# A change to a kernel

A Trainium2 kernel in raw Bass. Each change is traced through the code before it is run; then its result is given, and at the end why.

## The inputs

From the reference program:

~~~python
D_MODEL = 2048
BATCH = 1
SEQ = 256
DEPTH = 1
CHUNK = 64
MIX_WIDTH = D_MODEL
GLA_HEADS = 4
GLA_DV = MIX_WIDTH // 2 // GLA_HEADS
GLA_DK = GLA_DV // 2
GLA_GATE_RANK = 16
GLA_TAU = 16.0
RET_HEADS = 4
RET_DV = MIX_WIDTH // 2 // RET_HEADS
RET_DK = RET_DV
ROPE_BASE = 10000.0
PEER_HEADS = 8
PEER_NKEYS = 128
PEER_N = PEER_NKEYS * PEER_NKEYS
PEER_QDIM = 256
PEER_TOPK = 16
PEER_TOKEN_BLOCK = 128
LN_EPS = 1e-5
DEEPNORM_ALPHA = (2 * DEPTH) ** 0.25
DEEPNORM_BETA = (8 * DEPTH) ** -0.25
PROJ_SIZES = (GLA_HEADS * GLA_DK, GLA_HEADS * GLA_DK, GLA_HEADS * GLA_DV, GLA_HEADS * GLA_DV, GLA_GATE_RANK,
              RET_HEADS * RET_DK, RET_HEADS * RET_DK, RET_HEADS * RET_DV, RET_HEADS * RET_DV)
PROJ_COLS = sum(PROJ_SIZES)
VALUE_SLOTS = (2, 7)
kernel_name = "hybrid_gla_retention_peer_block"
_drawn_inputs = setup_inputs
def setup_inputs(seed: int = 0) -> dict:
    key = jax.random.key(seed)
    ks = jax.random.split(key, 16)
    f32 = jnp.float32
    def nrm(k, shape, scale):
        return jax.random.normal(k, shape, f32) * scale
    col_scale = jnp.concatenate([jnp.full((n,), DEEPNORM_BETA if i in VALUE_SLOTS else 1.0, f32)
                                 for i, n in enumerate(PROJ_SIZES)])
    return {
        "x": nrm(ks[0], (BATCH, SEQ, D_MODEL), 1.0),
        "w_in": nrm(ks[1], (DEPTH, D_MODEL, PROJ_COLS), D_MODEL ** -0.5) * col_scale,
        "w_gla_gate_up": nrm(ks[2], (DEPTH, GLA_GATE_RANK, GLA_HEADS * GLA_DK), GLA_GATE_RANK ** -0.5),
        "b_gla_gate": nrm(ks[3], (DEPTH, GLA_HEADS * GLA_DK), 0.1),
        "gla_norm_g": 1.0 + nrm(ks[4], (DEPTH, GLA_HEADS * GLA_DV), 0.02),
        "ret_norm_g": 1.0 + nrm(ks[5], (DEPTH, RET_HEADS * RET_DV), 0.02),
        "w_out": nrm(ks[6], (DEPTH, MIX_WIDTH, D_MODEL), MIX_WIDTH ** -0.5 * DEEPNORM_BETA),
        "ln1_g": 1.0 + nrm(ks[7], (DEPTH, D_MODEL), 0.02),
        "ln1_b": nrm(ks[8], (DEPTH, D_MODEL), 0.02),
        "w_peer_q": nrm(ks[9], (DEPTH, D_MODEL, PEER_HEADS * PEER_QDIM), D_MODEL ** -0.5),
        "peer_subkeys": nrm(ks[10], (DEPTH, PEER_HEADS, 2, PEER_NKEYS, PEER_QDIM // 2), (PEER_QDIM // 2) ** -0.5),
        "peer_u": nrm(ks[11], (DEPTH, PEER_N, D_MODEL), D_MODEL ** -0.5),
        "peer_v": nrm(ks[12], (DEPTH, PEER_N, D_MODEL), DEEPNORM_BETA),
        "ln2_g": 1.0 + nrm(ks[13], (DEPTH, D_MODEL), 0.02),
        "ln2_b": nrm(ks[14], (DEPTH, D_MODEL), 0.02),
    }
def setup_inputs(seed=0):
    import zlib
    import numpy as np
    out = dict(_drawn_inputs(seed))
    spreads = {}
    factors = {'gla_norm_g': 3.24, 'ret_norm_g': 3.302, 'ln2_g': 2.781, 'ln2_b': 2.788}
    for name, (base, spread) in spreads.items():
        noise = np.random.default_rng([zlib.crc32(name.encode()), seed]).standard_normal(out[name].shape)
        drawn = base * np.exp(spread * noise) if base else spread * noise
        out[name] = jnp.asarray(drawn.astype(out[name].dtype))
    for name, factor in factors.items():
        out[name] = (out[name] * factor).astype(out[name].dtype)
    return out
~~~

## The kernel

This version passes the check below. Parts that the changes do not touch are left out, as marked.

~~~python
import numpy as np
from contextlib import ExitStack
import concourse.bass as bass
from concourse import mybir
F32 = mybir.dt.float32
F32R = mybir.dt.float32r
U32 = mybir.dt.uint32
ALU = mybir.AluOpType
ACT = mybir.ActivationFunctionType
AX = mybir.AxisListType
P = 128
T, D = 256, 2048
TT, KT = T // P, D // P
CH = 64
NCH = T // CH
GH, GDK, GDV = 4, 128, 256
RH, RDK, RDV = 4, 256, 256
RANK = 16
PH, NK, TOPK = 8, 128, 16
COL = 512
EPS = 1e-5
ALPHA = 2 ** 0.25
LOW = -3.0e38
GQ, GV, GLR = 0, 1024, 3072
RQ, RV = GLR + RANK, GLR + RANK + 2048
U_PICK, U_TURN, U_SPREAD = 25, 51, 64
FAR = 768
S_CHUNK, S_FIRST = (5, 4), 2
S_PAIR = sum(S_CHUNK)
S_SLOTS = S_CHUNK[0]
S_PAIRS = P // S_PAIR
LN2_TURN = P // 4 - 1
UR = 6
U_UNROLL = 72
U_TWO = 48
A_END, V_END, B_END, O_END, Q_END = 6, 10, 14, 18, 22
STEPS = 8
VRING = 8
LEAD = 3
RING, HI_RING = 8, 4
LEVELS = 6
LOG_GAMMA = np.log(1.0 - 2.0 ** (-5.0 - np.arange(RH, dtype=np.float32))).astype(np.float32)
KEEP = {"ident": P, "iota": P}
MIX = {"cos": T, "sin": T, "scan": T, "masks": (LEVELS + 1) * P, "decay": 3 * RH * P}
# ... lines 45 to 65 left out
def build(nc, x, w_in, w_up, b_gate, gla_g, ret_g, w_out, ln1_g, ln1_b, w_q, subkeys, peer_u, peer_v,
          ln2_g, ln2_b, keep_c, mix_c, out):
    ctx = ExitStack()
    with ctx:
        sem = lambda name: ctx.enter_context(nc.semaphore(name))
        base = -(-nc.sbuf_base // 64) * 64
        K = 1024
        def at(name, off, shape, dt=F32):
            return nc.alloc_sbuf_tensor_at(name, shape, dt, offset=base + off)
        BIG, HT, WRK, CST = 0, 128 * K, 160 * K, 200 * K
# ... lines 76 to 132 left out
        HALF = D // 2
# ... lines 134 to 145 left out
        sp_w = at("sp_w", CST + 6144, [P, P])
        sp_rows = at("sp_rows", HT + 16 * K, [P, S_SLOTS, FAR])
        far_sum = at("far_sum", WRK + 32 * K, [P, FAR])
        ln2g_sb = at("ln2g_sb", WRK + 32 * K, [P, D])
        ln2b_sb = at("ln2b_sb", BIG, [P, D])
        h1_dram = nc.dram_tensor("h1_dram", [T, D], F32, kind="Internal").ap()
        NEAR = P * (P // 2) * P
        act_dram = nc.dram_tensor("act_dram", [2 * NEAR, 1], F32, kind="Internal").ap()
        act_near = act_dram[0:NEAR].rearrange("(j n) o -> j (n o)", j=P)
        act_far = act_dram[NEAR:2 * NEAR].rearrange("(i j t) o -> i j (t o)", j=P, t=P)
        at_dram = nc.dram_tensor("at_dram", [P, 2 * P], U32, kind="Internal").ap()
        gate_dram = nc.dram_tensor("gate_dram", [P, P], F32, kind="Internal").ap()
        def cols(tensor, table, name):
            off = 0
            for k, n in table.items():
                if k == name:
                    return tensor[:, off:off + n]
                off += n
# ... lines 164 to 175 left out
        LOW_ROW = 32
        STACK = LOW_ROW + RANK
        wup_sb = wup[0:STACK, :]
        glrT = at("glrT", CST + 4608, [P, T])
        ps = ctx.enter_context(nc.psum_tensor("ps", [P, 8, 512], F32))
        def bank(i, n=1):
            return ps[:, i:i + n, :].rearrange("p a b -> p (a b)")
# ... lines 183 to 185 left out
        def tile_w(half, il):
            return act_w[:, half, :, bass.ds(il, 1), :].rearrange("p q o t -> p q (o t)")
        def by_four(row):
            return row.rearrange("p (q t) -> p q t", t=4)
        def u_bank(i):
            return bank((0, 1, 7)[i % 3])
        def slot(j, f):
            return (4 * j + f) % UR
# ... lines 194 to 222 left out
        act_in = [sem(f"act_in{s}") for s in range(2)]
        row_in = [sem(f"row_in{s}") for s in range(S_SLOTS)]
        row_added, far_added = sem("row_added"), sem("far_added")
        last_in, y_done, y_pool, out_done = sem("last_in"), sem("y_done"), sem("y_pool"), sem("out_done")
        v_late, late_hi, late_lo, mlo_done, bank_read, gain_ps, shift_ps, shift_done, n_done = (sem(n) for n in ("v_late", "late_hi", "late_lo", "mlo_done", "bank_read", "gain_ps", "shift_ps", "shift_done", "n_done"))
# ... lines 228 to 233 left out
        def raw_count(g):
            return 16 * (g + 1) if not isinstance(g, int) or g < O_END else 16 * O_END + 64 * (g + 1 - O_END)
        def used(g, k=STEPS - 1):
            return RING + STEPS * g + k + 1
        def freed(g):
            return g + 1 if g < A_END - 2 else g + 1 - (A_END - 2)
# ... lines 240 to 242 left out
            def load_step(g, k, w, col):
                sp.wait_ge(step_free, STEPS * g + k + 1)
                sp.dma_start(raw[:, k, :].rearrange("p (k n) -> p k n", k=2), w_rows(w, k)[:, :, bass.ds(col, COL)]).then_inc(raw_in[k], 16)
            def load(g, w, col):
                for k in range(STEPS):
                    load_step(g, k, w, col)
# ... lines 249 to 307 left out
            def load_u(i, s):
                for q in range(4):
                    sp.dma_start(u_raw[s][32 * q:32 * q + 32, :].rearrange("p (b d) -> p b d", b=4),
                                 u_rows[bass.ds(i, 1), q].rearrange("i l b d -> l (i b) d")).then_inc(u_in[s], 16)
# ... lines 312 to 323 left out
            def far_store(n, s):
                sp.wait_ge(far_done, n + 1)
                sp.dma_start(act_far[bass.ds(n, 1)].rearrange("i j t -> (i j) t"), far_act[:, s, :]).then_inc(far_out[s], 16)
# ... lines 327 to 336 left out
            def load_v(i, s, freed=None):
                for h in range(2):
                    if freed is not None:
                        sp.wait_ge(v_free, freed + 2 * s + h + 1)
                    sp.dma_start(v_raw[:, 2 * s + h, :], v_rows[bass.ds(i, 1), :, half_row(h)].rearrange("i j d -> j (i d)")).then_inc(v_in[s], 16)
# ... lines 342 to 353 left out
            def beside(n):
                if n < 4:
                    sp.dma_start(v_late_raw[:, n, :], v_rows[P - 2 + n // 2][:, half_row(n % 2)]).then_inc(v_late, 16)
                elif n < 8:
                    a, c = n // 2 - 2, half_row(n % 2)
                    sp.dma_start(h1_again[:, a, c], h1_dram[a * P:(a + 1) * P, c]).then_inc(h1_in, 16)
                else:
                    sp.dma_start(ln2b_sb[:, half_row(n - 8)], ln2_b[0:1, half_row(n - 8)].to_broadcast([P, HALF])).then_inc(last_in, 16)
# ... lines 362 to 375 left out
            def store(a, b, done, n):
                c = slice(b * COL, (b + 1) * COL)
                sp.wait_ge(done, n)
                sp.dma_start(out[0, a * P:(a + 1) * P, c], h1_again[:, a, c]).then_inc(out_done, 16)
# ... lines 380 to 387 left out
        def act_turn(act, use, c):
            act.wait_ge(tr_done, use * 8 + c + 1)
            act.activation(xT_hi[:, 2 * c:2 * c + 2, :].rearrange("p a b -> p (a b)"), bank(4 + c % 4), ACT.Copy).then_inc(tr_hi, 1)
        def act_scaled_turn(act, c):
            act.wait_ge(tr_done, 16 + c + 1)
            for k in range(2):
                z, kt = bank(4 + c % 4)[:, k * T:(k + 1) * T], 2 * c + k
                act.activation(z, z, ACT.Identity, bias=ln_rows[:, 1, kt:kt + 1], scale=ln_rows[:, 0, kt:kt + 1])
            act.drain()
            act.activation(xT_hi[:, 2 * c:2 * c + 2, :].rearrange("p a b -> p (a b)"), bank(4 + c % 4), ACT.Copy).then_inc(tr_hi, 1)
        @block.scalar
        def _(act):
            def hi_steps(g, ks):
                for k in ks:
                    act.wait_ge(raw_in[k], raw_count(g))
                    act.wait_ge(step_free, used(g, k - HI_RING))
                    act.activation(w_hi[:, k % HI_RING, :], raw[:, k, :], ACT.Copy).then_inc(hi_done, 1)
            def evac_n(g, dst, tile):
                act.wait_ge(step_free, used(g))
                act.activation(dst[:, tile:tile + 4, :], bank(2 * (g % 2), 2).rearrange("p (a b) -> p a b", a=4), ACT.Copy).then_inc(acc_free, 1)
            def evac_t(g):
                act.wait_ge(step_free, used(g))
                act.activation(proj_v[:, :, (g - A_END) * COL:(g - A_END + 1) * COL], ps[:, 2 * (g % 2):2 * (g % 2) + 2, :], ACT.Copy).then_inc(acc_free, 1)
            def gate(g):
                act.wait_ge(step_free, used(g))
                if g > V_END:
                    act.wait_ge(acc_free, freed(g + 1))
                act.activation(sig[:], ps[:, 2 * (g % 2):2 * (g % 2) + 2, :], ACT.Sigmoid).then_inc(sig_done, 1)
            def level_exp(l):
                act.wait_ge(lvl_diff, l + 1)
                act.activation(lvl_e[:], lvl_e[:], ACT.Abs)
                act.drain()
                if l == 0:
                    act.wait_ge(lvl_free, 1)
                act.activation(lvl_x, lvl_e[:].rearrange("p h t -> p (h t)"), ACT.Exp, scale=-1.0).then_inc(lvl_exp, 1)
            def later_turns(g, use, lead=LEAD):
                for k in range(4, STEPS):
                    hi_steps(g, (k,))
                    act_turn(act, use, k - 4 + lead)
                for c in range(4 + lead, 8):
                    act_turn(act, use, c)
# ... lines 429 to 497 left out
            def evac_scores(n):
                if n == 0:
                    act.wait_ge(h1_made, TT)
                act.wait_ge(score_mm, n + 1)
                act.activation(scores[:, :, 4 * n:4 * n + 4, :].rearrange("p a r k -> p a (r k)"), ps[:, 4 + 2 * (n % 2):6 + 2 * (n % 2), :], ACT.Copy).then_inc(score_sb, 1)
# ... lines 503 to 510 left out
            def u_high(ii, j, fs):
                for f in fs:
                    act.wait_ge(ut_done, ii * 24 + 4 * j + f + 1)
                    act.activation(u_hi[:, slot(j, f), :], u_t[:, slot(j, f), :], ACT.Copy).then_inc(uhi_done, 1)
            def cross(ii, j, late):
                act.wait_ge(uparts_free, ii * 24 + 4 * j + UR + 4)
                act.activation(cross_sb[late][:], u_bank(j)[:, T:2 * T], ACT.Copy).then_inc(cross_done, 1)
            def gelu(ii, j, far):
                act.wait_ge(u_sum, ii * 6 + j + 1)
                z = u_bank(j)[:, 0:T]
                if far:
                    if not isinstance(ii, int) or ii * 6 + j >= P // 2 + 2:
                        act.wait_ge(far_out[j % 2], 16 * (ii * 3 + j // 2 - P // 4))
                    act.activation(far_act[:, j % 2, :], z[:, P:T], ACT.Gelu).then_inc(far_done, 1)
                act.activation(u_bank(j)[:, T:2 * T] if far else tile_w(0, ii * 6 + j), z if far else by_four(z), ACT.Gelu).then_inc(gelu_done, 1)
            def u_tile(ii, j, late=0, far=False):
                u_high(ii, j, (0, 1))
                cross(ii, j - 2, late)
                u_high(ii, j, (2, 3))
                gelu(ii, j - 2, far)
            def ones(n):
                act.activation(act_w[:, 1, 4 * n:4 * n + 4].rearrange("p q (a i) t -> p (q a) (i t)", i=P // 4), iota.unsqueeze(1).to_broadcast([P, 8, P]),
                               ACT.Copy, bias=1.0, scale=0.0).then_inc(ones_done, 1)
# ... lines 534 to 577 left out
            def v_first(s):
                act.wait_ge(v_in[s], 32)
                act.wait_ge(uparts_free, UR + 4 * (P - 1) + 2 * s + 1)
                act.activation(v_hi[:, 2 * s, :], v_raw[:, 2 * s, :], ACT.Copy).then_inc(v_hi_done, 1)
                act.wait_ge(spread_free, P - U_SPREAD)
                act.activation(by_four(m_hi[:, s, :]), tile_w(0, s), ACT.Copy).then_inc(m_hi_done, 1)
                if s:
                    cross(P // 6, 1, 1)
                    gelu(P // 6, 1, True)
                act.wait_ge(uparts_free, UR + 4 * (P - 1) + 2 * s + 2)
                act.activation(v_hi[:, 2 * s + 1, :], v_raw[:, 2 * s + 1, :], ACT.Copy).then_inc(v_hi_done, 1)
            def m_high(dst, i, half, done):
                act.activation(by_four(dst), tile_w(half, i - P // 2 * half), ACT.Copy).then_inc(done, 1)
            def v_high(ii, s, half):
                act.wait_ge(v_in[s], ii * 32 + 32)
                act.wait_ge(v_free, ii * 8 + 2 * s + 5)
                act.activation(v_hi[:, 2 * (s % 2), :], v_raw[:, 2 * s, :], ACT.Copy).then_inc(v_hi_done, 1)
                act.wait_ge(v_free, ii * 8 + 2 * s + 6)
                m_high(m_hi[:, s % 2, :], ii * 4 + s, half, m_hi_done)
                act.activation(v_hi[:, 2 * (s % 2) + 1, :], v_raw[:, 2 * s + 1, :], ACT.Copy).then_inc(v_hi_done, 1)
            def v_high_late(t):
                act.wait_ge(v_late, 64)
                for h in range(2):
                    act.activation(v_hi_late[:, 2 * t + h, :], v_late_raw[:, 2 * t + h, :], ACT.Copy).then_inc(late_hi, 1)
                m_high(m_hi4[:, 2 + t, :], P - 2 + t, 1, late_hi)
# ... lines 603 to 624 left out
            def last_scaled(a, b, n):
                act.wait_ge(shift_done, n)
                act.activation(h1_again[:, a, b * COL:(b + 1) * COL], h1_again[:, a, b * COL:(b + 1) * COL], ACT.Identity,
                               bias=shift[:, a:a + 1], scale=rstd[:, a:a + 1]).then_inc(n_done, 1)
# ... lines 629 to 638 left out
        def stat_block(dve, y, c):
            for a in range(TT):
                dve.bn_stats(stat6[:, 4 * a + c, :], y[:, a, c * COL:(c + 1) * COL])
        def norm_apply(dve, o, gain, shift, a, done):
            dve.scalar_tensor_tensor(o, o, mv[:, a, 0:1], gain, ALU.subtract, ALU.mult)
            dve.drain()
            dve.scalar_tensor_tensor(o, o, rstd[:, a:a + 1], shift, ALU.mult, ALU.add).then_inc(done, 1)
        def part(row, f0, n):
            return row.rearrange("p (q f l) -> p q f l", q=4, f=KT)[:, :, f0:f0 + n, :]
        def turn_lo(dve, use, c):
            dve.wait_ge(tr_hi, use * 8 + c + 1)
            sl = slice(2 * c, 2 * c + 2)
            dve.tensor_tensor(xT_lo[:, sl, :].rearrange("p a b -> p (a b)"), bank(4 + c % 4),
                              xT_hi[:, sl, :].rearrange("p a b -> p (a b)").bitcast(F32), ALU.subtract).then_inc(tr_lo, 1)
        @block.vector
        def _(dve):
            def w_low(k, done):
                dve.tensor_tensor(w_lo[:, k, 0:COL], raw[:, k, 0:COL], w_hi[:, k, 0:COL].bitcast(F32), ALU.subtract).then_inc(done, 1)
# ... lines 657 to 748 left out
            def head_stats(h):
                for a in range(TT):
                    dve.bn_stats(stat6[:, a * 8 + h, :], both_heads(h % 4)[:, a, :])
            def head_moments(first):
                dve.drain()
                for a in range(TT):
                    for h in range(first, first + 4):
                        n = a * 8 + h
                        dve.bn_aggr(mv[:, n, :], stat6[:, n:n + 1, :])
                dve.drain()
# ... lines 759 to 815 left out
            def y_last(a):
                g, c = O_END - 1, slice(3 * COL, 4 * COL)
                ins = dve.scalar_tensor_tensor(y_sb[:, a, c], x_again[:, a, c], float(ALPHA), ps[:, 2 * (g % 2) + a, :], ALU.mult, ALU.add)
                if a:
                    ins.then_inc(acc_free, 1)
                dve.drain()
                dve.bn_stats(stat6[:, 4 * a + 3, :], y_sb[:, a, c])
                dve.drain()
                dve.bn_aggr(mv[:, a, :], stat6[:, 4 * a:4 * a + 4, :])
                dve.drain()
                dve.tensor_scalar(var16[:, a:a + 1], mv[:, a:a + 1, 1], EPS, None, ALU.add).then_inc(ln_stat, 1)
            in_perm = lambda row, f0, n: row.rearrange("p (f q l) -> p q f l", f=KT, q=4)[:, :, f0:f0 + n, :]
            def ln1_block(f0, n, a):
                dve.wait_ge(ln_rstd, 1 + a)
                dve.tensor_scalar(in_perm(n_perm[:, a, :], f0, n), part(y_sb[:, a, :], f0, n), mv[:, a, 0:1], rstd[:, a:a + 1],
                                  ALU.subtract, ALU.mult).then_inc(n_block, 1)
# ... lines 832 to 847 left out
                turn_lo(dve, 2, c)
            dve.wait_ge(ln1_rows_in, 64)
            for a in range(TT):
                dve.tensor_tensor(part(h1_rows[:, a, :], 0, KT), in_perm(n_perm[:, a, :], 0, KT), part(ln1g_sb[:], 0, KT), ALU.mult)
            dve.drain()
            for a in range(TT):
                dve.tensor_tensor(h1_rows[:, a, :], h1_rows[:, a, :], ln1b_sb[:], ALU.add).then_inc(h1_made, 1)
            def u_quarter(ii, j, f, three=False):
                s = j % 3 if three else j % 2
                if f == 0:
                    if three:
                        before = 2 * (ii - 1) + j // 3 + 3 * (s < 2)
                    elif isinstance(ii, int) and ii == 0:
                        before = j // 2
                    else:
                        before = (ii - U_TWO // 6) * 3 + j // 2 + 3 + (U_TWO - 6) // 3
                    dve.wait_ge(u_in[s], before * 64 + 64)
                dve.wait_ge(uparts_free, ii * 24 + 4 * j + f + 1)
                dve.transpose(u_t[:, slot(j, f), :].rearrange("p (f b l) -> p b f l", f=4, b=4),
                              u_raw[s][:].rearrange("p (b f l) -> p b f l", b=4, l=32)[:, :, 4 * f:4 * f + 4, :]).then_inc(ut_done, 1)
            def route_best(stage, part):
                a, rows = part // 4, range(4 * (part % 4), 4 * (part % 4) + 4)
                sums = range(2 * part, 2 * part + 2)
                dve.drain()
                if stage == 0:
                    dve.wait_ge(score_sb, part % 4 + 1)
                    for r in rows:
                        dve.max(vals[:, a, r, 0:8], scores[:, a, r, :])
                elif stage == 1:
                    for r in rows:
                        dve.max_index(idx_u[:, a, r, 0:8], vals[:, a, r, 0:8], scores[:, a, r, :])
                        dve.match_replace(scores[:, a, r, :], vals[:, a, r, 0:8], scores[:, a, r, :], LOW)
                elif stage == 2:
                    for r in rows:
                        dve.max(vals[:, a, r, 8:16], scores[:, a, r, :])
                elif stage == 3:
                    v = vals[:, a].rearrange("p (h s) k -> p h s k", s=2)
                    for r in rows:
                        dve.max_index(idx_u[:, a, r, 8:16], vals[:, a, r, 8:16], scores[:, a, r, :])
                    dve.drain()
                    for n in sums:
                        h = n % PH
                        dve.tensor_tensor(cand[:, n, :].rearrange("p (a b) -> p a b", a=TOPK),
                                          v[:, h, 0, :].unsqueeze(2).to_broadcast([P, TOPK, TOPK]),
                                          v[:, h, 1, :].unsqueeze(1).to_broadcast([P, TOPK, TOPK]), ALU.add)
                elif stage == 4:
                    for n in sums:
                        dve.max(tops[:, n, 0:8], cand[:, n, :])
                elif stage == 5:
                    for n in sums:
                        dve.max_index(sel_u[:, n, 0:8], tops[:, n, 0:8], cand[:, n, :])
                        dve.match_replace(cand[:, n, :], tops[:, n, 0:8], cand[:, n, :], LOW)
                elif stage == 6:
                    for n in sums:
                        dve.max(tops[:, n, 8:16], cand[:, n, :])
                else:
                    for n in sums:
                        dve.max_index(sel_u[:, n, 8:16], tops[:, n, 8:16], cand[:, n, :])
            def route_split():
                dve.drain()
                dve.tensor_copy(gmax[:], tops[:, :, 0])
                dve.tensor_copy(idx_f[:].rearrange("p a h s k -> p (a h s k)"), idx_u[:].rearrange("p a r k -> p (a r k)"))
                dve.tensor_scalar(sel_ab[:, 0], sel_u[:], 4, None, ALU.logical_shift_right)
                dve.tensor_scalar(sel_ab[:, 1], sel_u[:], 15, None, ALU.bitwise_and)
                dve.drain()
                dve.tensor_tensor(tops[:], tops[:], gmax[:].unsqueeze(2).to_broadcast([P, TT * PH, TOPK]), ALU.subtract).then_inc(soft_d, 1)
                dve.tensor_copy(sel_f[:], sel_ab[:])
            def route_pick(s, a, stage, part):
                h0 = 4 * part
                p4 = pick.rearrange("p (h k) a -> p h k a", h=4)
                dve.drain()
                if stage == 0:
                    dve.wait_ge(iota_done, 1)
                    dve.tensor_tensor(pick, iota_ps[:, 0:TOPK].unsqueeze(1).to_broadcast([P, 4 * TOPK, TOPK]),
                                      sel_f[:, s, a * PH + h0:a * PH + h0 + 4].rearrange("p n k -> p (n k)").unsqueeze(2).to_broadcast([P, 4 * TOPK, TOPK]),
                                      ALU.is_equal)
                elif stage == 1:
                    dve.tensor_tensor(p4, p4, idx_f[:, a, h0:h0 + 4, s, :].unsqueeze(2).to_broadcast([P, 4, TOPK, TOPK]), ALU.mult)
                else:
                    dve.tensor_reduce(ijg[:, s, a, h0 * TOPK:(h0 + 4) * TOPK], pick, AX.X, ALU.add).then_inc(ijg_done, 1)
            def route_gates():
                dve.wait_ge(soft_e, 1)
                dve.drain()
                dve.tensor_reduce(gmax[:], tops[:], AX.X, ALU.add)
                dve.drain()
                dve.reciprocal(rstd[:], gmax[:])
                dve.drain()
                dve.tensor_tensor(ijg[:, 2].rearrange("p a (h k) -> p (a h) k", k=TOPK), tops[:],
                                  rstd[:].unsqueeze(2).to_broadcast([P, TT * PH, TOPK]), ALU.mult).then_inc(ijg_done, 1)
            dve.wait_ge(h1_out, 16)
            for m in range(2):
                for stage in range(8):
                    for a in range(TT):
                        route_best(stage, 4 * a + m)
            def u_add(ii, j, late=0):
                dve.wait_ge(cross_done, ii * 6 + j + 1)
                z = u_bank(j)[:, 0:T]
                dve.tensor_tensor(z, z, cross_sb[late][:], ALU.add).then_inc(u_sum, 1)
            for i in range(U_TURN // 6 * 6):
                for f in range(4):
                    u_quarter(i // 6, i % 6, f, three=6 <= i < U_TWO)
                    if i > 1 and f == 2:
                        u_add(i // 6, i % 6 - 2)
                    if i < 24 and i % 3 < 2 and f % 2:
                        n = i // 3 * 2 + i % 3
                        route_best(n % 8, 4 * (f // 2) + 2 + n // 8)
                    elif U_PICK <= i and f == 1:
                        n = i - U_PICK
                        route_pick(n // 12, n // 6 % 2, n % 3, n // 3 % 2)
                if i == 24:
                    route_split()
                elif i == 30:
                    route_gates()
            route_pick(1, 1, 2, 1)
            def place_picks():
                i, j = ijg[:, 0, 1, :], ijg[:, 1, 1, :]
                near, far, later = (pick_tmp[:, n, :] for n in range(3))
                dve.wait_ge(tok_in, 16)
                dve.drain()
                dve.tensor_scalar(near, j, float(P * P // 2), tok[:, 1:2], ALU.mult, ALU.add)
                dve.tensor_scalar(far, i, float(P * P), tok[:, 0:1], ALU.mult, ALU.add)
                dve.tensor_scalar(later, i, float(P // 2), None, ALU.is_ge)
                dve.drain()
                dve.scalar_tensor_tensor(near, i, 4.0, near, ALU.mult, ALU.add)
                dve.scalar_tensor_tensor(far, j, float(P), far, ALU.mult, ALU.add)
                dve.scalar_tensor_tensor(pick_at[:, 1, :], i, float(P), j, ALU.mult, ALU.add)
                dve.drain()
                dve.tensor_tensor(far, far, near, ALU.subtract)
                dve.drain()
                dve.tensor_tensor(far, far, later, ALU.mult)
                dve.drain()
                dve.tensor_tensor(pick_at[:, 0, :], far, near, ALU.add).then_inc(picks_done, 1)
            place_picks()
            with dve.Fori(U_TURN // 6, U_SPREAD // 6) as ii:
                for j in range(6):
                    for f in range(4):
                        u_quarter(ii, j, f)
                        if f == 2:
                            u_add(ii, j - 2, 1)
            for i in range(U_SPREAD // 6 * 6, U_SPREAD):
                for f in range(4):
                    u_quarter(i // 6, i % 6, f)
                    if f == 2:
                        u_add(i // 6, i % 6 - 2, 1)
            def hot_rows(q):
                if not isinstance(q, int) or q:
                    dve.wait_ge(spread_mm, q)
                dve.tensor_tensor(hot_j[:], iota.unsqueeze(1).to_broadcast([P, 4, P]),
                                  bank(4)[:, bass.ds(T + q * 4, 4)].unsqueeze(2).to_broadcast([P, 4, P]), ALU.is_equal)
            def hot_cols(q):
                for k in range(4):
                    t = bass.ds(q * 4 + k, 1)
                    ins = dve.tensor_scalar(hot_i[:, k, :], iota_ps, pick_i[:, t], bank(5)[:, t], ALU.is_equal, ALU.mult)
                ins.then_inc(hot_done, 1)
            def spread(q, r):
                dve.drain()
                dve.wait_ge(spread_mm, q + 1)
                g4 = act_w[:, :, bass.ds(q, 1)].rearrange("p h q i t -> p h (q i) t")
                dve.tensor_tensor(g4, g4, bank(2 + r).rearrange("p (t h i) -> p h i t", t=4, h=2), ALU.mult).then_inc(spread_free, 1)
            def weigh(ii, j):
                i = ii * 6 + j
                dve.drain()
                dve.wait_ge(gelu_done, i + 1)
                w = tile_w(1, i - P // 2)
                dve.tensor_tensor(w, w, by_four(u_bank(j)[:, T:2 * T]), ALU.mult).then_inc(gelu_free, 1)
            def u_spread_tile(ii, j, spreads=True, weighs=True):
                q = ii * 6 + j - U_SPREAD
                u_quarter(ii, j, 0)
                if spreads:
                    spread(q - 2, j % 2)
                u_quarter(ii, j, 1)
                if weighs:
                    weigh(ii, j - 3)
                u_quarter(ii, j, 2)
                u_add(ii, j - 2, 1)
                hot_rows(q)
                u_quarter(ii, j, 3)
                hot_cols(q)
            dve.wait_ge(ijg_sb, 1)
            for i in range(U_SPREAD, U_UNROLL):
                if i == U_SPREAD + 2:
                    dve.wait_ge(ones_done, 16)
                    dve.wait_ge(gelu_done, U_SPREAD)
                u_spread_tile(i // 6, i % 6, spreads=i > U_SPREAD + 1, weighs=i > U_SPREAD + 2)
            with dve.Fori(U_UNROLL // 6, 16) as ii:
                for j in range(6):
                    u_spread_tile(ii, j)
            dve.wait_ge(near_out, 64)
            with dve.Fori(16, P // 6) as ii:
                for j in range(6):
                    u_spread_tile(ii, j)
            for j in range(2):
                u_spread_tile(P // 6, j)
            weigh(P // 6, -1)
            spread(P - U_SPREAD - 2, 0)
            u_add(P // 6, 0, 1)
            spread(P - U_SPREAD - 1, 1)
            weigh(P // 6, 0)
            def row_add(n, j):
                c, k = j % S_SLOTS, n * S_PAIR + j
                dve.drain()
                dve.wait_ge(row_in[c], (n * 2 + j // S_SLOTS) * 16 + 16 if c < S_CHUNK[1] else n * 16 + 16)
                dve.scalar_tensor_tensor(far_sum[:], sp_rows[:, c, :], sp_w[:, slice(k, k + 1) if isinstance(n, int) else bass.ds(k, 1)], far_sum[:],
                                         ALU.mult, ALU.add).then_inc(row_added, 1)
            def weights(n, h, size):
                k = n * S_PAIR + h * S_CHUNK[0]
                k = slice(k, k + size) if isinstance(n, int) else bass.ds(k, size)
                dve.wait_ge(act_in[h], n * (16 * S_CHUNK[h]) + 16 * size)
                dve.tensor_tensor(sp_w[:, k], sp_w[:, k], sp_gate[:, k], ALU.mult)
            def m_low(ml, mh, i, half, done):
                dve.tensor_tensor(by_four(ml), tile_w(half, i - P // 2 * half), by_four(mh.bitcast(F32)), ALU.subtract).then_inc(done, 1)
            def v_low(ii, s, half, added=()):
                dve.wait_ge(v_hi_done, ii * 8 + 2 * s + 1)
                ins = dve.tensor_tensor(v_lo[:, 2 * s, :], v_raw[:, 2 * s, :], v_hi[:, 2 * (s % 2), :].bitcast(F32), ALU.subtract)
                if isinstance(ii, int) and ii == 0:
                    dve.wait_ge(m_hi_done, s + 1)
                    m_low(m_lo[:, s % 2, :], m_hi[:, s % 2, :], s, 0, v_lo_done)
                else:
                    ins.then_inc(v_lo_done, 1)
                for n, j in added:
                    row_add(n, j)
                dve.wait_ge(v_hi_done, ii * 8 + 2 * s + 2)
                dve.tensor_tensor(v_lo[:, 2 * s + 1, :], v_raw[:, 2 * s + 1, :], v_hi[:, 2 * (s % 2) + 1, :].bitcast(F32), ALU.subtract).then_inc(v_lo_done, 1)
            def v_low_late(t):
                dve.wait_ge(late_hi, 3 * t + 3)
                for h in range(2):
                    dve.tensor_tensor(v_late_lo[:, 2 * t + h, :], v_late_raw[:, 2 * t + h, :], v_hi_late[:, 2 * t + h, :].bitcast(F32), ALU.subtract)
                m_low(m_lo4[:, 2 + t, :], m_hi4[:, 2 + t, :], P - 2 + t, 1, late_lo)
            v_low(0, 0, 0)
            u_add(P // 6, 1, 1)
            weigh(P // 6, 1)
            for s in range(1, 4):
                v_low(0, s, 0)
            dve.memset(far_sum[:], 0.0)
            dve.wait_ge(gate_in, 16)
            for s in range(4):
                v_low(1, s, 0)
            def v_low_added(n, h, half):
                weights(n, h, S_CHUNK[h])
                for s in range(4):
                    v_low(S_FIRST + n * 2 + h, s, half, added=[(n, h * S_CHUNK[0] + c) for c in range(S_CHUNK[h]) if c * 4 // S_CHUNK[h] == s])
            for half in range(2):
                with dve.Fori(half * (S_PAIRS // 2), (half + 1) * (S_PAIRS // 2)) as n:
                    for h in range(2):
                        v_low_added(n, h, half)
            weights(S_PAIRS, 0, P - S_PAIRS * S_PAIR)
            for s in range(4):
                v_low(P // 4 - 2, s, 1, added=[(S_PAIRS, s)] if s < P - S_PAIRS * S_PAIR else ())
                if s == 1:
                    dve.wait_ge(h1_in, 64)
                    dve.drain()
                    far = h1_again[:, 1, D - FAR:]
                    dve.scalar_tensor_tensor(far, far, float(ALPHA), far_sum[:], ALU.mult, ALU.add).then_inc(far_added, 1)
                if s % 2 == 0:
                    v_low_late(s // 2)
            def low_end(h, s):
                dve.wait_ge(v_hi_done, 2 * (P - 4) + 2 * h + s + 1)
                return dve.tensor_tensor(v_lo[:, 2 * s + h, :], v_raw[:, 2 * s + h, :], v_hi_end[:, 2 * s + h, :].bitcast(F32), ALU.subtract)
            for s in range(2):
                low_end(0, s)
                dve.wait_ge(m_hi_done, P - 4 + s + 1)
                m_low(m_lo4[:, s, :], m_hi4[:, s, :], P - 4 + s, 1, v_lo_done)
            for s in range(2):
                low_end(1, s).then_inc(v_lo_done, 1)
            dve.wait_ge(last_in, 64)
            def last_bank(a, b):
                c = slice(b * COL, (b + 1) * COL)
                if (a, b) != (1, 3):
                    dve.wait_ge(sum_done, 4 * a + b + 1)
                    n = HALF - FAR if (a, b) == (1, 2) else COL
                    o = h1_again[:, a, b * COL:b * COL + n]
                    dve.scalar_tensor_tensor(o, o, float(ALPHA), bank(4 * a + b)[:, 0:n], ALU.mult, ALU.add).then_inc(bank_read, 1)
                dve.drain()
                dve.bn_stats(stat6[:, 4 * a + b, :], h1_again[:, a, c])
            def last_moments(a):
                dve.drain()
                dve.bn_aggr(mv[:, a, :], stat6[:, 4 * a:4 * a + 4, :])
                dve.drain()
                dve.tensor_scalar(var16[:, a:a + 1], mv[:, a:a + 1, 1], EPS, None, ALU.add).then_inc(ln_stat, 1)
            def last_shift(a):
                dve.wait_ge(ln_rstd, 3 + a)
                dve.scalar_tensor_tensor(shift[:, a:a + 1], mv[:, a, 0:1], -1.0, rstd[:, a:a + 1], ALU.mult, ALU.mult).then_inc(shift_done, 1)
            def last_apply(a, b):
                c = slice(b * COL, (b + 1) * COL)
                dve.wait_ge(gain_ps, b + 1)
                if a:
                    dve.wait_ge(shift_ps, b + 1)
                norm_apply(dve, h1_again[:, a, c], bank(b), bank(4 + b) if a else ln2b_sb[:, c], a, y_done)
            dve.memset(power[:], -0.5)
            last_bank(1, 3)
            for b in range(4):
                last_bank(0, b)
            last_moments(0)
            last_bank(1, 0)
            last_shift(0)
            last_apply(0, 0)
            last_bank(1, 1)
            last_apply(0, 1)
            last_bank(1, 2)
            last_moments(1)
            last_shift(1)
            for b in range(3):
                last_apply(1, b)
        @block.gpsimd
        def _(pool):
            def lo_steps(g, ks):
                for k in ks:
                    pool.wait_ge(hi_done, STEPS * g + k + 1)
                    pool.tensor_tensor(w_lo[:, k, :], raw[:, k, :], w_hi[:, k % HI_RING, :].bitcast(F32), ALU.subtract).then_inc(lo_done, 1)
            def ln_power(n, c):
                pool.wait_ge(ln_stat, n)
                pool.tensor_tensor(rstd[:, c], var16[:, c], power[:, c], ALU.pow).then_inc(ln_rstd, 1)
            def head_power(n):
                pool.wait_ge(stat_done, n + 1)
                half = lambda t: t.rearrange("p (a h) -> p a h", a=TT)[:, :, 4 * n:4 * n + 4]
                pool.tensor_tensor(half(rstd), half(var16), half(power), ALU.pow).then_inc(rstd_done, 1)
            for k in range(2):
                pool.wait_ge(hi_done, k + 1)
                pool.tensor_tensor(w_lo[:, k, COL:2 * COL], raw[:, k, COL:2 * COL], w_hi[:, k, COL:2 * COL].bitcast(F32), ALU.subtract).then_inc(lo_done, 1)
            lo_steps(0, range(2, STEPS))
            with pool.Fori(1, V_END) as g:
                lo_steps(g, range(STEPS))
            lo_steps(V_END, range(2))
            head_power(0)
            lo_steps(V_END, range(2, STEPS))
            lo_steps(V_END + 1, range(STEPS))
            lo_steps(V_END + 2, range(2))
            head_power(1)
            lo_steps(V_END + 2, range(2, STEPS))
            with pool.Fori(B_END - 1, O_END) as g:
                lo_steps(g, range(STEPS))
            lo_steps(O_END, range(2))
            for a in range(TT):
                ln_power(1 + a, slice(a, a + 1))
            pool.wait_ge(n_block, 10)
            lo_steps(O_END, range(2, STEPS))
            with pool.Fori(O_END + 1, Q_END) as g:
                lo_steps(g, range(STEPS))
            def u_low(ii, n):
                r = n % UR
                pool.wait_ge(uhi_done, ii * 24 + n + 1)
                pool.tensor_tensor(u_lo[:, r, :], u_t[:, r, :], u_hi[:, r, :].bitcast(F32), ALU.subtract).then_inc(ulo_done, 1)
            with pool.Fori(0, P // 6) as ii:
                for n in range(24):
                    u_low(ii, n)
            for n in range(8):
                u_low(P // 6, n)
            def act_gather(k):
                n, j = divmod(k, S_PAIR)
                h = j // S_CHUNK[0]
                if n and j in (0, S_CHUNK[0]):
                    pool.wait_ge(act_in[h], 16 * S_CHUNK[h] * n)
                pool.indirect_dma_start(sp_w[:, k:k + 1], None, act_dram, bass.IndirectOffsetOnAxis(ap=sp_at[:, 0, k:k + 1], axis=0)).then_inc(act_in[h], 16)
            def row_gather(k):
                n, j = divmod(k, S_PAIR)
                if j >= S_SLOTS:
                    pool.wait_ge(row_added, k - S_SLOTS + 1)
                elif n:
                    pool.wait_ge(row_added, k - S_CHUNK[1] + 1)
                c = j % S_SLOTS
                pool.indirect_dma_start(sp_rows[:, c, :], None, peer_v[0], bass.IndirectOffsetOnAxis(ap=sp_at[:, 1, k:k + 1], axis=0), element_offset=D - FAR).then_inc(row_in[c], 16)
            pool.wait_ge(spread_mm, P - U_SPREAD)
            pool.wait_ge(hot_done, P - U_SPREAD)
            pool.dma_start(sp_at[:].rearrange("p s k -> p (s k)"), at_dram).then_inc(picks_in, 16)
            pool.wait_ge(near_out, 64)
            pool.wait_ge(picks_in, 16)
            pool.wait_ge(uparts_free, UR + 4 * P)
            for k in range(S_SLOTS):
                row_gather(k)
            for s in range(2):
                pool.wait_ge(far_out[s], 16 * P // 4)
            pool.dma_start(sp_gate[:], gate_dram).then_inc(gate_in, 16)
            for k in range(S_PAIR):
                act_gather(k)
            def add_tile(k):
                n, j = divmod(k, S_PAIR)
                h = j // S_CHUNK[0]
                return 4 * (S_FIRST + 2 * n + h) + (j - h * S_CHUNK[0]) * 4 // S_CHUNK[h]
            def m_low(i):
                pool.wait_ge(m_hi_done, i + 1)
                pool.tensor_tensor(by_four(m_lo[:, i % 2, :]), tile_w(i // (P // 2), i % (P // 2)), by_four(m_hi[:, i % 2, :].bitcast(F32)), ALU.subtract).then_inc(mlo_done, 1)
            k = S_SLOTS
            for i in range(4, P - 4):
                m_low(i)
                while k < P and add_tile(k - S_SLOTS) < i:
                    row_gather(k)
                    if k - S_SLOTS + S_PAIR < P:
                        act_gather(k - S_SLOTS + S_PAIR)
                    k += 1
            def last_rest(a, b, n):
                o, c = h1_again[:, a, b * COL:(b + 1) * COL], slice(b * COL, (b + 1) * COL)
                pool.wait_ge(n_done, n)
                pool.tensor_tensor(o, o, ln2g_sb[:, c], ALU.mult)
                pool.drain()
                pool.tensor_tensor(o, o, ln2b_sb[:, c], ALU.add).then_inc(y_pool, 1)
            ln_power(3, slice(0, 1))
            last_rest(0, 2, 1)
            ln_power(4, slice(1, 2))
            last_rest(0, 3, 2)
            last_rest(1, 3, 3)
        @block.tensor
        def _(pe):
            by_tile = lambda s, a, k: s[:, a, k * P:(k + 1) * P]
            def turn(src, use, c, ready, n):
                q = use * 8 + c
                pe.wait_ge(ready, n)
                if c >= 4:
                    pe.wait_ge(tr_lo, q - 3)
                for k in range(2):
                    for a in range(TT):
                        o = (k * TT + a) * P
                        ins = pe.transpose(bank(4 + c % 4)[:, o:o + P], by_tile(src, a, 2 * c + k), ident)
                ins.then_inc(tr_done, 1)
            def three(o, lh, ll, rh, rl, start, stop, lint=False):
                pe.matmul(o, lh, rh, start=start, stop=False, skip_group_check=lint)
                pe.matmul(o, lh, rl, start=False, stop=False, skip_group_check=lint)
                return pe.matmul(o, ll, rh, start=False, stop=stop, skip_group_check=lint)
            def acc_wait(g):
                if A_END - 2 <= g < A_END + 2:
                    pe.wait_ge(rot_done, g - (A_END - 2) + 1)
                else:
                    pe.wait_ge(acc_free, freed(g))
            def steps_n(g, ks=range(STEPS), between=None):
                for k in ks:
                    if k == 0:
                        acc_wait(g)
                    if g == 0 and k < 2:
                        pe.wait_ge(lo_half, k + 1)
                    else:
                        pe.wait_ge(lo_done, STEPS * g + k + 1)
                    for kt in (2 * k, 2 * k + 1):
                        if between and kt % 2:
                            between()
                        if g == 0 and k < 2 and kt % 2:
                            pe.wait_ge(lo_done, k + 1)
                        for n in range(4):
                            c = slice(kt % 2 * COL + n * P, kt % 2 * COL + (n + 1) * P)
                            o = ps[:, 2 * (g % 2) + n // 2, (n % 2) * T:(n % 2 + 1) * T]
                            ins = three(o, w_hi[:, k % HI_RING, c], w_lo[:, k, c], xT_hi[:, kt, :], xT_lo[:, kt, :],
                                        kt == 0 and n % 2 == 0, kt == KT - 1, lint=True)
                    ins.then_inc(step_free, 1)
            def steps_t(g, ks=range(STEPS)):
                for k in ks:
                    if k == 0:
                        acc_wait(g)
                    pe.wait_ge(lo_done, STEPS * g + k + 1)
                    for kt in (2 * k, 2 * k + 1):
                        c = slice(kt % 2 * COL, (kt % 2 + 1) * COL)
                        for a in range(TT):
                            t = slice(a * P, (a + 1) * P)
                            ins = three(ps[:, 2 * (g % 2) + a, :], xT_hi[:, kt, t], xT_lo[:, kt, t], w_hi[:, k % HI_RING, c], w_lo[:, k, c],
                                        kt == 0, kt == KT - 1)
                    ins.then_inc(step_free, 1)
            def turned_group(g, steps, src, use, ready, lead=LEAD):
                for c in range(lead):
                    turn(src, use, c, *ready(c))
                for k in range(STEPS):
                    pe.wait_ge(tr_lo, 8 * use + k + 1)
                    steps(g, (k,))
                    if k + lead < 8:
                        turn(src, use, k + lead, *ready(k + lead))
            pe.sem_inc(acc_free, 2)
            def keep_busy(o, operand, n):
                for _ in range(n):
                    pe.matmul(o, operand[:, 0:P], operand, start=True, stop=True)
            pe.wait_ge(busy_rows, 1)
            keep_busy(bank(7)[:, 0:T], hot_j[:, 0:2, :].rearrange("p a b -> p (a b)"), 4)
            pe.wait_ge(keep_in, 16)
            ready = lambda c: (x_in[c // 2] if c else x_half, 16)
            turn(x_sb, 0, 0, *ready(0))
            for k in range(STEPS):
                pe.wait_ge(tr_lo, k + 1)
                if k < 2:
                    steps_n(0, (k,), between=lambda: turn(x_sb, 0, k + 1, *ready(k + 1)))
                else:
                    steps_n(0, (k,))
                if 0 < k < 6:
                    turn(x_sb, 0, k + 2, *ready(k + 2))
            pe.wait_ge(glrw_lo, 1)
            for kt in range(KT):
                ins = pe.matmul(bank(4), glr_both[:, kt, :], xT[:, :, kt, :], start=kt == 0, stop=kt == KT - 1)
            ins.then_inc(glr_done, 1)
            steps_n(1, range(3))
            pe.wait_ge(wup_in, 48)
            pe.wait_ge(glrT_done, 1)
            for h in range(GH):
                ins = pe.matmul(bank(5, 2)[:, h * T:(h + 1) * T], wup_sb[:, h * P:(h + 1) * P], glrT[0:STACK, :], start=True, stop=True)
            ins.then_inc(logit_done, 1)
            steps_n(1, range(3, STEPS))
            steps_n(2)
            head_t = lambda t, h, a: t[:, h, a * P:(a + 1) * P]
            chunk = lambda t, h, c: t[:, h, c * CH:(c + 1) * CH]
            def far_scores():
                pe.wait_ge(decay_done, 1)
                for h in range(GH):
                    for a in range(TT):
                        pe.matmul(bank(4)[0:CH, (h * TT + a) * CH:(h * TT + a + 1) * CH], chunk(k_out, h, 2 * a), chunk(q_in, h, 2 * a + 1), start=True, stop=True)
                    for c in range(2):
                        pe.matmul(bank(5)[c * CH:(c + 1) * CH, h * P:(h + 1) * P], chunk(k_out, h, c),
                                  q_far[:, h, 2 - 2 * c:4 - 2 * c, :].rearrange("p c n -> p (c n)"), start=True, stop=True)
            def level(n):
                if n:
                    pe.wait_ge(lvl_ready, n)
                if n == 1:
                    pe.wait_ge(far_sb, 1)
                if n >= 2:
                    pe.wait_ge(lvl_acc, n - 1)
                kk, qq = (lvl_k, lvl_q) if n else (proj_n[:, 4:8, :], proj_n[:, 0:4, :])
                for h in range(GH):
                    for a in range(TT):
                        o = (h * TT + a) * P
                        ins = pe.matmul(bank(4 if n else 6, 2)[:, o:o + P], head_t(kk, h, a), head_t(qq, h, a), start=True, stop=True)
                ins.then_inc(lvl_mm, 1)
            for n in range(LEVELS + 1):
                steps = steps_n if 3 + n // 2 < A_END else steps_t
                steps(3 + n // 2, range(4 * (n % 2), 4 * (n % 2) + 4))
                if n == 0:
                    far_scores()
                level(n)
            steps_t(A_END, range(4, STEPS))
            rq, rk = (proj_n[:, n:n + 8, :].rearrange("p (h s) t -> p h s t", s=2) for n in (8, 16))
            def ret_scores(h):
                for b, (keys, queries) in enumerate(((0, 0), (1, 1), (0, 1))):
                    o = ((h % 2) * 3 + b) * P
                    for s in range(2):
                        ins = pe.matmul(bank(4 + 2 * (h // 2), 2)[:, o:o + P], rk[:, h, s, keys * P:(keys + 1) * P],
                                        rq[:, h, s, queries * P:(queries + 1) * P], start=s == 0, stop=s == 1)
                return ins
            def head_out(h, near, far, ret):
                v = [proj_v[:, a, K * ret + h * GDV:K * ret + (h + 1) * GDV] for a in range(TT)]
                o = [bank(4 + h)[:, a * GDV:(a + 1) * GDV] for a in range(TT)]
                pe.matmul(o[0], near(h, 0), v[0], start=True, stop=True)
                pe.matmul(o[1], near(h, 1), v[1], start=True, stop=False)
                return pe.matmul(o[1], far(h), v[0], start=False, stop=True)
            def gla_out(h):
                head_out(h, lambda h, a: head_t(a_gla, h, a), lambda h: a_far[:, h, :], 0).then_inc(o_mm, 1)
            def ret_out(h):
                head_out(h, lambda h, a: a_ret[:, h, a, :], lambda h: a_ret[:, h, 2, :], 1).then_inc(ro_mm, 1)
            steps_t(A_END + 1)
            steps_t(A_END + 2, range(4))
            pe.wait_ge(lvl_acc, LEVELS)
            gla_out(0)
            gla_out(1)
            steps_t(A_END + 2, range(4, STEPS))
            steps_t(A_END + 3, range(1))
            gla_out(2)
            gla_out(3)
            steps_t(A_END + 3, range(1, 6))
            pe.wait_ge(rot_done, RH)
            pe.wait_ge(o_norm, GH)
            for h in (0, 2):
                ret_scores(h)
                ret_scores(h + 1).then_inc(rs_mm, 1)
            steps_t(A_END + 3, range(6, STEPS))
            steps_t(V_END, range(4))
            pe.wait_ge(ra_done, 2)
            ret_out(0)
            ret_out(1)
            steps_t(V_END, range(4, STEPS))
# ... lines 1407 to 1446 left out
            def query_scores(n):
                pe.wait_ge(acc_free, freed(O_END + n + 2))
                if n >= 2:
                    pe.wait_ge(score_sb, n - 1)
                for a in range(TT):
                    for k in range(4):
                        r = 4 * n + k
                        ins = pe.matmul(bank(4 + 2 * (n % 2) + a)[:, k * NK:(k + 1) * NK], qT[:, r, a * P:(a + 1) * P], skT[:, r, :], start=True, stop=True)
                ins.then_inc(score_mm, 1)
# ... lines 1456 to 1462 left out
            def spread(q, r, first):
                pe.wait_ge(hot_done, q + 1)
                if not first:
                    pe.wait_ge(spread_free, q - 1)
                for k in range(4):
                    ins = pe.matmul(bank(2 + r)[:, k * P:(k + 1) * P], hot_j[:, k, :], hot_i[:, k, :], start=True, stop=True)
                ins.then_inc(spread_mm, 1)
# ... lines 1470 to 1538 left out
            def v_tile(i, s):
                if not isinstance(i, int):
                    pe.wait_ge(mlo_done, i - 3)
                for h in range(2):
                    pe.wait_ge(v_lo_done, 2 * i + h + 1)
                    for a in range(TT):
                        ins = v_products(s, h, a)
                    ins.then_inc(v_free, 1)
# ... lines 1547 to 1562 left out
_INS = ["x", "w_in", "w_gla_gate_up", "b_gla_gate", "gla_norm_g", "ret_norm_g", "w_out", "ln1_g", "ln1_b",
        "w_peer_q", "peer_subkeys", "peer_u", "peer_v", "ln2_g", "ln2_b"]
def kernel(**inputs):
# ... lines 1566 to 1570 left out
    for name, a in [(n, inputs[n]) for n in _INS] + [("keep_c", keep_c), ("mix_c", mix_c)]:
        a = np.ascontiguousarray(a)
        arrays[f"in_{name}"] = a
        args.append(nc.dram_tensor(f"in_{name}", a.shape, mybir.dt.from_np(a.dtype), kind="ExternalInput").ap())
    args.append(nc.dram_tensor("out_0", (1, T, D), F32, kind="ExternalOutput").ap())
# ... lines 1576 to 1579 left out
~~~

## The check

Each version is built for the chip and then run in the instruction-level simulator with its race detector on. The run must end, and the outputs must be finite and agree with the reference within bounds. A version can fail by a data race, a semaphore race, a deadlock, NaN or inf, wrong values, a read of memory that it has not written, or a refusal by the build. The simulator fills memory that was never written with NaN and refuses most reads of bytes that still belong to an earlier tile.

## Change 1, to the kernel above

~~~diff
--- before.py
+++ after.py
@@ -1045,7 +1045,7 @@
             weigh(P // 6, 0)
             def row_add(n, j):
                 c, k = j % S_SLOTS, n * S_PAIR + j
-                dve.drain()
+                dve.wait_ge(row_added, k + 1)
                 dve.wait_ge(row_in[c], (n * 2 + j // S_SLOTS) * 16 + 16 if c < S_CHUNK[1] else n * 16 + 16)
                 dve.scalar_tensor_tensor(far_sum[:], sp_rows[:, c, :], sp_w[:, slice(k, k + 1) if isinstance(n, int) else bass.ds(k, 1)], far_sum[:],
                                          ALU.mult, ALU.add).then_inc(row_added, 1)
@@ -1078,7 +1078,7 @@
             weigh(P // 6, 1)
             for s in range(1, 4):
                 v_low(0, s, 0)
-            dve.memset(far_sum[:], 0.0)
+            dve.memset(far_sum[:], 0.0).then_inc(row_added, 1)
             dve.wait_ge(gate_in, 16)
             for s in range(4):
                 v_low(1, s, 0)
@@ -1201,9 +1201,9 @@
             def row_gather(k):
                 n, j = divmod(k, S_PAIR)
                 if j >= S_SLOTS:
-                    pool.wait_ge(row_added, k - S_SLOTS + 1)
+                    pool.wait_ge(row_added, k - S_SLOTS + 2)
                 elif n:
-                    pool.wait_ge(row_added, k - S_CHUNK[1] + 1)
+                    pool.wait_ge(row_added, k - S_CHUNK[1] + 2)
                 c = j % S_SLOTS
                 pool.indirect_dma_start(sp_rows[:, c, :], None, peer_v[0], bass.IndirectOffsetOnAxis(ap=sp_at[:, 1, k:k + 1], axis=0), element_offset=D - FAR).then_inc(row_in[c], 16)
             pool.wait_ge(spread_mm, P - U_SPREAD)
~~~

### Trace

1. The hunks in order.
   - Hunk 1: `row_add` loses `dve.drain()` and gains `dve.wait_ge(row_added, k + 1)`. It touches `far_sum`, `sp_rows`, `sp_w`, `row_in` and `row_added`.
   - Hunk 2: `dve.memset(far_sum[:], 0.0)` gains `.then_inc(row_added, 1)`.
   - Hunk 3: both `row_added` waits in `row_gather` rise by one.

2. Count on the Vector queue. The memset brings `row_added` to 1. `row_add(0, 0)` has k = 0, waits for 1 and leaves 2. k = 1 waits for 2. In a middle trip, n = 7 and j = 3 give k = 66: 66 adds and the memset make 67, and the wait asks for 67. The last add has n = S_PAIRS = 128 // 9 = 14 and j = 1, so k = 127. It waits for 128 and leaves 129. Each wait equals the full count of prior increments, so only the previous `row_add` (or the memset) can meet it. No wait here is unreachable.

3. Is the chain on `far_sum` still ordered without the drain? Add k reads and writes `far_sum`. Its wait needs the completion increment of add k-1, which wrote it. For k = 0 it needs the memset. The chain closes at `.then_inc(row_added, 1)`.

4. Pool side. For j >= 5, slot j-5 was last read by add k-5, whose completion makes the count k-5+2, which is the new wait. Example: k = 5 waits for 2, the memset plus add 0. For n >= 1 and j <= 3, the last reader is add k-4. k = 9 reuses slot 0 after add 5, and waits for 9 - 4 + 2 = 7, the memset plus adds 0 to 5. For j = 4 the last reader is k-9, so k-4+2 is stricter. Does the stricter wait cycle? Its row is for add k, and adds up to k-4 need only earlier rows. The slots close, and so does the deadlock question. The early gathers, k = 0 to 4, wait on nothing from this semaphore.

5. The removed drain also stood after other Vector writes. Which operands of `row_add` do they produce? The scalar is `sp_w[:, k]`, and its last writer is in `weights`: `dve.tensor_tensor(sp_w[:, k], sp_w[:, k], sp_gate[:, k], ALU.mult)`. That instruction has no `then_inc`.

6. Run the first trip, n = 0, h = 0. The queue holds the memset (count 1), `wait_ge(gate_in, 16)`, four `v_low(1, s, 0)`, then `weights(0, 0, 5)`, which writes `sp_w` columns 0 to 4. Next `v_low(2, 0, 0)` waits on `v_hi_done` for 17, issues one `tensor_tensor` into `v_lo`, and calls `row_add(0, 0)`. For h = 0 and s = 0 the list holds c with c * 4 // 5 == 0, so c = 0 and 1. The add waits for `row_added` 1, already met by the memset before `weights`, and for `row_in[0]` 16, a gather into `sp_rows`. It then reads `sp_w` column 0.

7. Does any of these waits imply that `weights` has completed? `row_added` 1 comes from an instruction older than it. `row_in[0]` comes from Pool's early gather, independent of it. `v_hi_done` 17 comes from `v_high(2, 0)`, an ACT copy that depends on `v_in` and `v_free`; nothing printed makes either depend on `weights`, which signals nobody. The following `v_lo` subtraction carries `v_lo_done`, but the Vector queue does not wait on that before the add. No printed wait orders the write before the scalar read.

8. Does queue order suffice? The Trainium skill, on the VectorE page, says the automatic pipeline flush does not make a same-engine read-after-write safe, and names a [P,1] scalar operand as a stale read. It also measured that one intervening Vector op removes the staleness, and here the `v_lo` subtraction intervenes. So wrong numbers on silicon are not certain. That observation is no semaphore or drain, however, and the check's race detector looks for an ordering between the two accesses.

9. The other trips. h = 1: `weights(0, 1, 4)` writes columns 5 to 8, and `row_add(0, 5)` waits for 6, met by add 4, which precedes that `weights`. In a middle trip, n = 7 and h = 0, k = 63 waits for 64, also from before `weights(7, 0, 5)`. The tail, `weights(14, 0, 2)` then k = 126 waiting for 127, is the same. Every batch has the gap at its first add.

10. Remaining places. The read of `far_sum` before `far_added` keeps its own `dve.drain()` at s == 1, after adds 126 and 127. `sp_w` gathers write other columns and `weights` still waits on `act_in[h]`. Those close.

11. Weighing: the semaphore arithmetic is exact, and `far_sum` and `sp_rows` are ordered. The removed drain was the only printed ordering from `weights` to the scalar read of `sp_w`, on every schedule. It is met first at `row_add(0, 0)`. The forecast is a data race on `sp_w`, with a residual chance that the detector accepts the intervening instruction.

Verdict before the run: it fails with a data race (chance of passing: 12 in 100).

### Result

The version failed with a data race.

~~~text
RaceCondition: Single-core race (core 0)
READ(sp_w_126) without proper synchronization with prior op WRITE(sp_w_126) which is DVE instruction #1608, but this READ is only synchronized with DVE instructions through #1604.
Prior Instruction I-6330 : DVE TensorTensor out=[dt.float32@sp_w_126_set:R[DVE_tmp_6335][[128, 128], [1, 5]]] in=[dt.float32@sp_w_126_set:R[DVE_tmp_6335][[128, 128], [1, 5]], dt.float32@sp_gate_125_set:R[DVE_tmp_6337][[128, 128], [1, 5]]] op=AluOpType.mult 
Current Instruction I-6357 : DVE TensorScalarPtr wait:S[row_in0]>=R[DVE_tmp_6354] out=[dt.float32@far_sum_128_set:[[768, 128], [1, 768]]] in=[dt.float32@sp_rows_127_set:[[3840, 128], [1, 768]], dt.float32@sp_w_126_set:R[DVE_tmp_6335][[128, 128], [1, 1]], dt.float32@far_sum_128_set:[[768, 128], [1, 768]]] op0=AluOpType.mult reverse0=False op1=AluOpType.add reverse1=False apply_transpose=False is_tensor_scalar_addr=False is_scalar_tensor_tensor=True is_tensor_tensor_scan=False negate_second_output=False  update:S[row_added]++1
~~~

## Trying a fix

Steps 5 to 7 found this: I-6330 is the five-column multiply in `weights`, #1604 an older instruction, I-6357 the add reading `sp_w_126`. A repair must complete that multiply first. One drain inside `weights` covers both halves and the tail.

~~~diff
--- before.py
+++ after.py
@@ -1055,4 +1055,5 @@
                 dve.wait_ge(act_in[h], n * (16 * S_CHUNK[h]) + 16 * size)
                 dve.tensor_tensor(sp_w[:, k], sp_w[:, k], sp_gate[:, k], ALU.mult)
+                dve.drain()
             def m_low(ml, mh, i, half, done):
                 dve.tensor_tensor(by_four(ml), tile_w(half, i - P // 2 * half), by_four(mh.bitcast(F32)), ALU.subtract).then_inc(done, 1)
~~~

Each batch multiply is now drained before any of its adds reads a column, while `row_added` still chains `far_sum` from add to add. The drain changes no semaphore count and waits on nothing from another engine. The remaining risk is a wait on `row_added` in a left-out line, which the memset's extra increment would make one too weak, or an ordering that the removed drains supplied elsewhere. Both look less likely than a pass. Chance of passing: 87 in 100.

The patched version passed the check.

The run confirms that a completed multiply in `weights` removes the reported race and that the shifted `row_added` counts pass with it; the patched version was not run on a chip. The patch cures the fault and keeps the whole change. The forecast's worry about left-out `row_added` waits was a guess, and no failure bore it out.

## Why change 1 failed

On the Vector queue, a read after a write needs a drain or a wait that the write's completion leads to, by an increment on the write or on a later Vector compute instruction. The message applies this rule, and the Trainium skill's VectorE page agrees that the automatic flush is not enough. Before the change, the `dve.drain()` in every `row_add` gave that order. A chip would likely read correct values behind the intervening subtraction (not run), but that measurement is no guarantee.

The trace in hindsight. Steps 5 to 7 decided it and hold: the `sp_w` write signals nobody, and the awaited `row_added` value is reached before it. Recounted: k = 66 meets 67, k = 127 waits for 128 and leaves 129, k = 9 needs 7 in `row_gather`, `v_low(2, 0, 0)` waits for 17, k = 63 waits for 64 and k = 126 for 127. The result settles the doubt left in steps 8 and 11: the checker does not accept the intervening subtraction as an order. The patched version keeps the shifted semaphore counts and passes, which supports steps 2 to 4, and no second fault was named. The chip question raised in step 8 stays open. Step 7 rested in part on ACT's calls of `v_high`, which are left out; the message bears it out, since the read was synchronized only through #1604, older than the multiply.

To carry over. When a drain is replaced by a semaphore wait for one buffer, list every operand of the guarded instruction and its last writer on that engine. Check that the awaited increment comes after each of those writers, or that a drain or another wait still covers the writer, here for the scalar in `sp_w` as well as `far_sum`.
